# A change to a kernel

A Trainium2 kernel in raw Bass. Each change is traced through the code before it is run; then its result is given, and at the end why.

## The inputs

From the reference program:

~~~python
D_MODEL = 1024
BATCH = 1
SEQ = 256
DEPTH = 1
N_MIXERS = 2
RMS_EPS = 1e-5
SSD_EXPAND = 2
SSD_D_INNER = SSD_EXPAND * D_MODEL
SSD_HEADDIM = 64
SSD_N_HEADS = SSD_D_INNER // SSD_HEADDIM
SSD_N_GROUPS = 4
SSD_HEADS_PER_GROUP = SSD_N_HEADS // SSD_N_GROUPS
SSD_D_STATE = 128
SSD_D_CONV = 4
SSD_CHUNK = 128
SSD_GN = SSD_N_GROUPS * SSD_D_STATE
SSD_CONV_DIM = SSD_D_INNER + 2 * SSD_GN
SSD_IN_DIM = SSD_D_INNER + SSD_CONV_DIM + SSD_N_HEADS
DA_HEAD_DIM = 64
DA_N_HEADS = D_MODEL // (2 * DA_HEAD_DIM)
DA_Q_BLOCK = 128
MEM_LEN = 256
XA_N_HEADS = 4
XA_HEAD_DIM = D_MODEL // XA_N_HEADS
N_EXPERTS = 32
TOP_K = 4
D_FF = D_MODEL
SWIGLU_LIMIT = 7.0
SWIGLU_ALPHA = 1.702
MOE_BLOCK = 256
N_SSD_LAYERS = (DEPTH + N_MIXERS - 1) // N_MIXERS
N_DA_LAYERS = DEPTH // N_MIXERS
kernel_name = 'hybrid_ssd_diffattn_memxattn_moe'
~~~

The reference program's inputs, by name, type and shape:

~~~text
x: float32 [1, 256, 1024]
mem: float32 [1, 256, 1024]
mixer_norm: float32 [1, 1024]
xattn_norm: float32 [1, 1024]
mem_norm: float32 [1, 1024]
ffn_norm: float32 [1, 1024]
ssd_w_in: float32 [1, 1024, 5152]
ssd_conv_w: float32 [1, 4, 3072]
ssd_conv_b: float32 [1, 3072]
ssd_dt_bias: float32 [1, 32]
ssd_a_log: float32 [1, 32]
ssd_d: float32 [1, 32]
ssd_norm: float32 [1, 2048]
ssd_w_out: float32 [1, 2048, 1024]
da_w_qkv: float32 [0, 1024, 3072]
da_lambda_q1: float32 [0, 64]
da_lambda_k1: float32 [0, 64]
da_lambda_q2: float32 [0, 64]
da_lambda_k2: float32 [0, 64]
da_subln: float32 [0, 128]
da_w_o: float32 [0, 1024, 1024]
xa_w_q: float32 [1, 1024, 1024]
xa_w_kv: float32 [1, 1024, 2048]
xa_w_o: float32 [1, 1024, 1024]
moe_w_router: float32 [1, 1024, 32]
moe_b_router: float32 [1, 32]
moe_w_gate_up: float32 [1, 32, 1024, 2048]
moe_b_gate_up: float32 [1, 32, 2048]
moe_w_down: float32 [1, 32, 1024, 1024]
moe_b_down: float32 [1, 32, 1024]
final_norm: float32 [1024]
~~~

## The kernel

This version passes the check below. Parts that the changes do not touch are left out, as marked.

~~~python
from contextlib import ExitStack
import concourse.bass as bass
from concourse import mybir
F32 = mybir.dt.float32
F32R = mybir.dt.float32r
I32 = mybir.dt.int32
U32 = mybir.dt.uint32
ALU = mybir.AluOpType
ACT = mybir.ActivationFunctionType
AX_X = mybir.AxisListType.X
ds = bass.ds
P = 128
SEQ = 256
TC = SEQ // P
D = 1024
KD = D // P
# ... lines 17 to 20 left out
XH, XHD = 4, 256
NE, TOPK = 32, 4
SLOTS = 64
# ... lines 24 to 26 left out
PAIRS = NE // 2
# ... lines 28 to 31 left out
WP = 4096
EP = 2048
GP, DP = 4, 2
# ... lines 35 to 37 left out
def build(nc, x, mem, mixer_norm, xattn_norm, mem_norm, ffn_norm, w_in, conv_w, conv_b, dt_bias, a_log,
          d_skip, ssd_norm, w_out, xa_w_q, xa_w_kv, xa_w_o, w_router, b_router, w_gate_up, b_gate_up,
          w_down, b_down, final_norm, out):
    with ExitStack() as ctx:
        def sb(name, shape, dt=F32):
            return ctx.enter_context(nc.sbuf_tensor(name, shape, dt))
        def sem(name):
            return ctx.enter_context(nc.semaphore(name))
# ... lines 46 to 49 left out
        wring, wring_at = big("wring", 3 * WP)
# ... lines 51 to 53 left out
        def part(base, first, end, r=None, **sizes):
            v = base[:, first:end]
            return v.rearrange(r, **sizes) if r else v
# ... lines 57 to 94 left out
        qT = part(ring, 6144, 8192, r="p (k s) -> p k s", k=KD)
# ... lines 96 to 98 left out
        pr = part(sq, 0, 2048, r="p (t h m) -> p t h m", t=TC, h=XH)
        prT = part(mid, 4096, 6144, r="p (h c s) -> p h c s", h=XH, c=2)
# ... lines 101 to 106 stand in the diff
        sg = part(wring, 6400, 6912, r="p (j h s) -> p j h s", j=4, h=2)
        bdn = part(wring, 7168, 8192)
        g_fin = part(wring, 7168, 8192)
        xn = part(wring, 0, 2048, r="p (t n) -> p t n", t=TC)
        gus = part(wring, 2048, 3072)
        gu = part(wring, 3072, 4096, r="p (a j h s) -> p a j h s", a=2, j=4, h=2)
        yg = part(wring, 2048, 4096, r="p (t n) -> p t n", t=TC)
        ysb = sb("ysb", [P, 512])
        state = ysb
        diag, above = part(lo_ring, 3840, 3968), part(lo_ring, 3968, 4096)
        cst = sb("cst", [P, 4, P])
        ident, tri, stri, ones = (cst[:, n, :] for n in range(4))
        wdt_f, wdt_at = big("wdt", KD * HEADS)
        wdt = part(wdt_f, 0, KD * HEADS, r="p (k h) -> p k h", k=KD)
# ... lines 121 to 123 left out
        wrt = sb("wrt", [P, KD, NE])
# ... lines 125 to 129 left out
        eps = sb("eps", [P, 1])
        warm = sb("warm", [P, 1])
        nrm = sb("nrm", [P, 6, 2])
        rst = sb("rst", [P, 6, 2])
# ... lines 134 to 153 left out
        iota_i = sb("iota_i", [P, 2 * SLOTS], I32)
        iota = sb("iota", [P, 2 * SLOTS])
# ... lines 156 to 158 left out
        col = sb("col", [P, 3])
        cnt = sb("cnt", [P, 3])
# ... lines 161 to 174 stand in the diff
                             "nt_act", "dt_ps", "dt_e", "dt_s", "da_ok", "ac_ps", "u_ps", "conv_done",
                             "silu_done", "z_ps", "z_done", "xs_ps", "xs_done", "bt_ps", "bt_sb", "dec_in",
                             "dec_ok"))
        acx_ok, rall_ok, l_ok, diag_ok = sem("acx_ok"), sem("rall_ok"), sem("l_ok"), sem("diag_ok")
        (prep_ps, cb_ok, exp_ok, mt_ok, main_ps, st_ok, xde_ok, y_read, u_ok, ssu_ok, kv_ps,
         kv_sb, stdu, un_ok, ut_ps, ut_hi, ut_lo, wo_ps, h_ok) = (
            sem(n) for n in ("prep_ps", "cb_ok", "exp_ok", "mt_ok", "main_ps", "st_ok",
                             "xde_ok", "y_read", "u_ok", "ssu_ok", "kv_ps", "kv_sb", "stdu", "un_ok", "ut_ps",
                             "ut_hi", "ut_lo", "wo_ps", "h_ok"))
        (q_ps, q_sb, sc_ps, nmax, pexp, pn_ok, pT_ps, pT_sb, pv_ps, pv_sb) = (
            sem(n) for n in ("q_ps", "q_sb", "sc_ps", "nmax", "pexp", "pn_ok", "pT_ps", "pT_sb", "pv_ps",
                             "pv_sb"))
# ... lines 187 to 206 stand in the diff
        pieces += [cols(w_in, 0, DI + 512 * n) for n in range(4)]
        pieces += [cols(w_in, 0, 512 * n) for n in range(4)]
# ... lines 209 to 215 left out
        KV_BANK = (0, 1, 0, 1, 0, 1, 3, 7)
# ... lines 217 to 264 left out
        def dn_w(s):
            return slot(GP + s).rearrange("p (k n) -> p k n", k=4)
        def dn_last(n):
            return gu_slot(n).rearrange("p (k n) -> p k n", k=4)
        gu_dram = w_gate_up.rearrange("e (s p k) n -> e s p k n", p=P, k=2)
        dn_dram = w_down.rearrange("e (s p k) n -> e s p k n", p=P, k=4)
# ... lines 271 to 273 left out
        def load_down(sp, e, s):
            sp.dma_start(dn_w(s), dn_dram[e, s, :, :, :]).then_inc(d_ready[s], 16)
        block = ctx.enter_context(nc.Block())
        @block.sync
        def _(sp):
# ... lines 279 to 317 left out
            sp.wait_ge(sums_ok, 1)
# ... lines 319 to 324 left out
            def reload_down(e, i, c):
                for s in range(DP):
                    sp.wait_ge(dn_used, 2 * DP * i + (DP * (c - 1) + s + 1))
                    load_down(sp, e, s)
            reload_gate_up(2, 0, 2)
            with sp.Fori(0, PAIRS - 4, 1) as i:
# ... lines 331 to 335 left out
                reload_gate_up(e + 2, 0, e + 2)
            sp.wait_ge(cnt_ps, 1)
# ... lines 338 to 344 stand in the diff
                sp.wait_ge(dn_used, DP * NE)
                with sp.Fori(0, EXTRA_PAIRS, 1) as q:
                    for c in range(2):
                        e = sp.value_load(lst_i[0:1, ds(2 * q + (16 + c), 1)], min_val=0, max_val=NE - 1)
                        reload_gate_up(e, q, NE + c)
# ... lines 350 to 356 stand in the diff
        @block.gpsimd
        def _(pool):
# ... lines 359 to 363 left out
            nc.gpsimd.memset(eps[:, :], EPS)
            nc.gpsimd.memset(ident, 0.0)
            settle(nc.gpsimd.memset(cst[:, 1:4, :], 1.0))
            nc.gpsimd.affine_select(out=ident, in_=ident, compare_op=ALU.not_equal, fill=1.0, base=0,
# ... lines 368 to 372 left out
            settle(nc.gpsimd.iota(iota_i[:, :], pattern=[[0, 2], [1, SLOTS]], base=1, channel_multiplier=0))
            for chunk in range(CHUNKS):
                r = slice(NE * chunk, NE * (chunk + 1))
# ... lines 376 to 383 left out
            for c in range(TC):
                nc.gpsimd.tensor_tensor(rall[:, c, :, :], by8[:, :].unsqueeze(2).to_broadcast([P, HPG, P]),
                                        acx[:, c, :].unsqueeze(1).to_broadcast([P, HPG, P]),
                                        ALU.mult).then_inc(rall_ok, 1)
        @block.tensor
        def _(pe):
            mm, tr = nc.tensor.matmul, nc.tensor.transpose
# ... lines 391 to 396 left out
            tr(ps[7][:, 128:176], rows_b[0:48, :], ident[0:48, 0:48]).then_inc(par_ps, 1)
# ... lines 398 to 441 left out
            def split_tokens(n, t, bank, x_hl, k0=0, ks=range(KD), start=True, stop=True):
                xh, xl = x_hl
                for k in ks:
                    if k % 4 == 0:
                        pe.wait_ge(wl_ok, 2 * SPLIT.index(n) + k // 4 + 1)
# ... lines 447 to 452 left out
            def split_T(n, banks, x_hl, done, guard):
                for b in range(2):
                    guard(b)
                    for m in range(2):
                        for k in range(KD):
                            if k % 4 == 0:
                                pe.wait_ge(wl_ok, 2 * SPLIT.index(n) + k // 4 + 1)
# ... lines 460 to 535 left out
            def keys_values(quarter):
# ... lines 537 to 539 left out
                bank = ps[KV_BANK[i]]
                if 2 <= i < 6 and quarter % 2 == 0:
                    pe.wait_ge(kv_sb, i - 1)
                if i < 4:
                    m = quarter % 2
                    dst, c0 = bank[:, SEQ * m:SEQ * (m + 1)], (2 * half + m) * P
                    for k in range(KD):
                        if k % 4 == 0:
                            pe.wait_ge(wl_ok, 2 * SPLIT.index(n) + k // 4 + 1)
# ... lines 549 to 552 left out
                else:
                    rows = slice(P * half, P * (half + 1))
                    for k in range(4 * (quarter % 2), 4 * (quarter % 2) + 4):
                        if k % 4 == 0:
                            pe.wait_ge(wl_ok, 2 * SPLIT.index(n) + k // 4 + 1)
# ... lines 558 to 618 left out
            for n, t in ((0, 0), (1, 0), (0, 1), (1, 1)):
                split_tokens(W_OUT + 2 + n, t, 4 + 2 * n + t, (uTh, uTl), k0=KD, start=False).then_inc(wo_ps, 1)
# ... lines 621 to 624 left out
            def queries(b, m, ks):
                for k in ks:
                    if k % 4 == 0:
                        pe.wait_ge(wl_ok, 2 * SPLIT.index(W_Q) + k // 4 + 1)
# ... lines 629 to 638 left out
            for b in range(2):
                queries(b, 1, range(KD)).then_inc(q_ps, 1)
# ... lines 641 to 684 left out
            for half in range(2):
                pe.wait_ge((hT_act, hT_dve)[half], 2)
                for j in range(4):
                    last = mm(ps[0][NE * j:NE * (j + 1), 0:SEQ], wrt[:, 4 * half + j, :], xr[:, 4 * half + j, :],
# ... lines 689 to 691 left out
            for t in range(TC):
                last = mm(ps[2][:, NE * t:NE * (t + 1)], lgT[:, P * t:P * (t + 1)], sel[:, :], start=True, stop=True)
            last.then_inc(lg_ps, 1)
            for t in range(TC):
                for n in range(2):
                    last = mm(ps[4 + 2 * n + t][:, :], ident, h[:, t, 512 * n:512 * (n + 1)], start=True, stop=True)
            last.then_inc(sums_ok, 1)
            pe.wait_ge(mask_ok, 1)
            mm(ps[1][:, 0:NE], stri, mask[:, 0, :], start=True, stop=True)
            mm(ps[1][:, NE:2 * NE], stri, mask[:, 1, :], start=True, stop=False)
            mm(ps[1][:, NE:2 * NE], ones, mask[:, 0, :], start=False, stop=True).then_inc(rank_ps, 1)
            G_BANK, D_BANK = 3, 2
            def first_gather():
                for half in range(2):
                    for m in range(4):
                        k = 4 * (m // 2) + 2 * half + m % 2
                        for t in range(TC):
                            last = mm(ps[(D_BANK, G_BANK)[half]][:, P * m:P * (m + 1)], xn[:, t, P * k:P * (k + 1)],
                                      onehot[:, t, :, :], start=t == 0, stop=t == TC - 1)
                    last.then_inc((first_ps, gath_b)[half], 1)
            def gather_half(i, pair, half):
# ... lines 713 to 716 left out
                for m in range(4):
                    k = 4 * (m // 2) + 2 * half + m % 2
                    for t in range(TC):
                        last = mm(ps[G_BANK][:, P * m:P * (m + 1)], xn[:, t, P * k:P * (k + 1)],
                                  onehot[:, t, :, :], start=t == 0, stop=t == TC - 1)
                last.then_inc((gath_a, gath_b)[half], 1)
            def scatter_transpose(i, c):
                pe.wait_ge(scat_ok, 2 * i + c)
                for t in range(TC):
                    last = tr(ps[D_BANK][:, P * t:P * (t + 1)], scat[:, t, :], ident)
                last.then_inc(st_ps, 1)
            def gate_up(i, c):
                for s in range(GP):
                    if s % 2 == 0:
                        pe.wait_ge((xsa_ok, xsb_ok)[s // 2], i + (c // 2 + 1))
                    n = GP * (c % 2) + s
                    pe.wait_ge(g_ready[n], 16 * i + 16 * (c // 2 + 1))
                    w = gu_w(n)
                    for kk in range(2):
                        m = 4 * (s // 2) + 2 * kk + s % 2
                        for a in range(2):
                            for half in range(2):
                                c0 = 1024 * a + 512 * half
                                last = mm(ps[a][SLOTS * half:SLOTS * (half + 1), :], xs[:, m, c % 2, :],
                                          w[:, kk, c0:c0 + 512], start=s + kk == 0, stop=s + kk == GP)
                    last.then_inc(gu_used, 1)
            def transposes(i, c):
                pe.wait_ge(gus_act, 2 * i + (c + 1))
                pe.wait_ge(gus_dve, 2 * i + (c + 1))
                for a in range(2):
                    for j in range(4):
# ... lines 748 to 785 stand in the diff
                    gather_half(i, 1, 1)
            def biases_and_list():
                pe.wait_ge(gate_ok, 1)
                for t in range(TC):
                    last = tr(ps[D_BANK][0:NE, P * t:P * (t + 1)], gate[:, t, :], ident)
                last.then_inc(gT_ps, 1)
                pe.wait_ge(gT_ok, 1)
                pe.wait_ge(ld_bdn, 16)
                for n in range(2):
                    for t in range(TC):
                        mm(ps[4 + 2 * n + t][:, :], scatT[0:NE, P * t:P * (t + 1)],
                           bdn[0:NE, 512 * n:512 * (n + 1)], start=False, stop=True, skip_group_check=True)
                pe.wait_ge(mask4_ok, 1)
                for t in range(TC):
                    last = mm(ps[D_BANK][:, 256:257], mask4[:, t, :], ones[:, 0:1], start=t == 0, stop=t == TC - 1)
                last.then_inc(cnt_ps, 1)
                pe.wait_ge(val_ok, 1)
                mm(ps[D_BANK][:, 258:259], stri, cnt[:, 0:1], start=True, stop=True).then_inc(pos_ps, 1)
                pe.wait_ge(pick_ok, 1)
                mm(ps[D_BANK][0:1, 272:288], col[:, 0:1], pick[:, :], start=True, stop=True)
                mm(ps[D_BANK][0:1, 288:304], col[:, 1:2], pick[:, :], start=True, stop=True)
                mm(ps[D_BANK][0:1, 304:305], cnt[:, 0:1], ones[:, 0:1], start=True, stop=True).then_inc(lst_ps, 1)
# ... lines 808 to 811 left out
            gate_up(0, 0)
            transposes(0, 0)
            with pe.Fori(0, MIDDLE, 1) as i:
                regular(i, 1)
                regular(i, 2, False)
            biases_and_list()
            extra = pe.value_load(lst_i[0:1, 32:33], min_val=0, max_val=MAX_EXTRA)
# ... lines 819 to 828 stand in the diff
                    gather_half(q, PAIRS, 1)
                    for c in (NE, NE + 1):
                        pe.wait_ge(gate_b, 2 * q + c)
                        pe.wait_ge(up_b, 2 * q + c)
                        gate_up(q, c)
                        transposes(q, c)
# ... lines 835 to 841 stand in the diff
                return nc.scalar.activation(out_, in_, func, **kw)
            act_.dma_start(rows_a[0:96, :], conv_w.rearrange("j (c p) -> (j c) p", p=P)).then_inc(ld_rows, 16)
            act_.dma_start(rows_a[96:120, :], conv_b.rearrange("(c p) -> c p", p=P)).then_inc(ld_rows, 16)
            for r0, v in ((0, mixer_norm), (8, xattn_norm)):
                act_.dma_start(rows_b[r0:r0 + KD, :], v.rearrange("(c p) -> c p", p=P)).then_inc(ld_rows, 16)
            def norm_stats(n, src, junk):
                for t in range(TC):
                    if n >= 2:
                        act_.wait_ge(h_ok, 4 * (n - 2) + 2 * t + 2)
                    fn(junk[:, t, :], src[:, t, :], ACT.Square, accum_out=nrm[:, n, t:t + 1])
                    act_.drain()
                    fn(nrm[:, n, t:t + 1], nrm[:, n, t:t + 1], ACT.Sqrt, bias=eps[:, 0:1],
                       scale=1.0 / D).then_inc(std, 1)
            def load_sqrt():
                fn(warm[:, 0:1], eps[:, 0:1], ACT.Sqrt)
                act_.drain()
            def norm_out(n, dst, gains, bank0=0):
                for k in range(4, KD):
                    act_.wait_ge(nt_ps, 4 * n + k // 2 + 1)
                    src = ps[bank0 + k // 2][:, SEQ * (k % 2):SEQ * (k % 2 + 1)]
                    scale = 1.0 if gains is None else parT[:, gains + k:gains + k + 1]
                    fn(dst[:, k, :], src, ACT.Copy, scale=scale).then_inc(nt_act, 1)
            def w_hi(n, half):
# ... lines 865 to 870 left out
                fn(hi, raw_, ACT.Copy).then_inc(wh_ok, 1)
# ... lines 872 to 879 left out
            fn(xz[0], xT[:, :, :], ACT.Copy).then_inc(xz_hi, 1)
            def tap(n):
# ... lines 882 to 886 left out
                for m in range(2):
                    w = convw_c + 3 * NCONV + c0 + m
                    last = fn(cv[:, n % 4, m, :], ps[2 * (p % 2) + b][:, SEQ * m:SEQ * (m + 1)], ACT.Identity,
                              scale=parT[:, w:w + 1], bias=parT[:, convb_c + c0 + m:convb_c + c0 + m + 1])
# ... lines 891 to 917 left out
            for b in range(4):
                act_.wait_ge(nt_ps, 4 + b + 1)
                for k in (2 * b, 2 * b + 1):
                    last = fn(mem_hl[0][:, k, :], ps[4 + b][:, SEQ * (k % 2):SEQ * (k % 2 + 1)], ACT.Copy,
                              scale=parT[:, g_mem + k:g_mem + k + 1])
# ... lines 923 to 933 left out
            fn(btok, ps[7][:, :].rearrange("p (g n) -> p g n", g=GROUPS), ACT.Copy).then_inc(bt_sb, 1)
# ... lines 935 to 941 left out
            def state_out(i):
                if i % 2 == 0:
                    act_.wait_ge(main_ps, i + 1)
                    fn(state[:, :], ps[6][:, :], ACT.Copy).then_inc(st_ok, 1)
            def kv_out(i):
                act_.wait_ge(kv_ps, i + 1)
                src = ps[KV_BANK[i]][:, :]
                if i < 4:
                    fn(kT[:, 2 * i:2 * i + 2, :], src.rearrange("p (m s) -> p m s", m=2),
                       ACT.Copy).then_inc(kv_sb, 1)
                else:
                    n = (i - 4) // 2
                    fn(vv[:, i % 2, 512 * n:512 * (n + 1)], src, ACT.Copy).then_inc(kv_sb, 1)
# ... lines 955 to 971 left out
            fn(rsu[:, :], ssu[:, :], ACT.Sqrt, bias=eps[:, 0:1], scale=1.0 / GW_).then_inc(stdu, 1)
# ... lines 973 to 975 left out
            def uT_out(j):
                act_.wait_ge(ut_ps, j + 1)
                for k in (2 * j, 2 * j + 1):
                    last = fn(uTh[:, k, :], ps[(j + 2) % 4][:, SEQ * (k % 2):SEQ * (k % 2 + 1)], ACT.Copy,
                              scale=parT[:, g_ssd + k:g_ssd + k + 1])
# ... lines 981 to 995 left out
            for b in range(4):
                act_.wait_ge(nt_ps, 8 + b + 1)
                for k in (2 * b, 2 * b + 1):
                    last = fn(xq[0][:, k, :], ps[4 + b][:, SEQ * (k % 2):SEQ * (k % 2 + 1)], ACT.Copy,
                              scale=parT[:, g_xa + k:g_xa + k + 1])
# ... lines 1001 to 1004 left out
            for b in range(4):
                act_.wait_ge(q_ps, b + 1)
                fn(qT[:, 2 * b:2 * b + 2, :], ps[b][:, :].rearrange("p (m s) -> p m s", m=2), ACT.Copy,
                   scale=XHD ** -0.5).then_inc(q_sb, 1)
            for hd in range(XH):
                act_.wait_ge(nmax, hd + 1)
                for t in range(TC):
                    n = 2 * hd + t
                    last = fn(pr[:, t, hd, :], ps[hd][:, SEQ * t:SEQ * (t + 1)], ACT.Exp,
                              bias=att[:, 0, n:n + 1], accum_out=att[:, 1, n:n + 1])
# ... lines 1015 to 1018 left out
            for hd in range(XH):
                act_.wait_ge(pv_ps, hd + 1)
                fn(xo[0][:, 2 * hd:2 * hd + 2, :], ps[hd][:, :].rearrange("p (m s) -> p m s", m=2),
                   ACT.Copy).then_inc(oh_ok, 1)
            w_hi(W_O + 1, 0)
            w_hi(W_O + 1, 1)
            def first_out(half):
                act_.wait_ge((first_ps, gath_b)[half], 1)
                fn(xs[:, 4 * half:4 * half + 4, :, :].rearrange("p m j c -> p (m j c)"), ps[2 + half][:, :],
                   ACT.Copy).then_inc((xsa_ok, xsb_ok)[half], 1)
            def tokens_out(i, pair, half):
                act_.wait_ge((gath_a, gath_b)[half], i + (pair + half))
                fn(xs[:, 4 * half:4 * half + 4, :, :].rearrange("p m j c -> p (m j c)"), ps[3][:, :],
                   ACT.Copy).then_inc((xsa_ok, xsb_ok)[half], 1)
            def scatter_out(i, c):
                act_.wait_ge(st_ps, 2 * i + c)
                fn(scatT[:, :], ps[2][:, 0:SEQ], ACT.Copy).then_inc(sT_ok, 1)
            def gate_out(i, c):
                act_.wait_ge(gu_used, 2 * GP * i + GP * (c + 1))
                fn(gus[:, 0:512].rearrange("p (j q) -> p j q", j=4), ps[0][:, :].rearrange("p (q j) -> p j q", j=4),
                   ACT.Copy).then_inc(gus_act, 1)
            def sigmoid(i, c):
                act_.wait_ge(lim_ok, 2 * i + (c + 1))
                fn(sg[:, :, :, :], gu[:, 0, :, :, :], ACT.Sigmoid, scale=ALPHA).then_inc(sg_ok, 1)
            def down_out(i, c):
                act_.wait_ge(dn_used, 2 * DP * i + DP * (c + 1))
                fn(ysb[:, :], ps[2][:, :], ACT.Copy).then_inc(y_ok, 1)
            def hT_out(t):
                act_.wait_ge(hT_ps, 2 * t + 1)
                fn(xr[:, 0:4, P * t:P * (t + 1)], ps[2 * t][:, :].rearrange("p (k s) -> p k s", k=4),
                   ACT.Copy).then_inc(hT_act, 1)
# ... lines 1050 to 1057 left out
            fn(nrm[:, 3, 0:1], nrm[:, 3, 0:1], ACT.Sqrt, bias=eps[:, 0:1], scale=1.0 / D).then_inc(std, 1)
# ... lines 1059 to 1062 left out
            fn(nrm[:, 3, 1:2], nrm[:, 3, 1:2], ACT.Sqrt, bias=nrm[:, 5, 1:2], scale=1.0 / D).then_inc(std, 1)
            hT_out(1)
            act_.wait_ge(rt_ps, 1)
            fn(lgT, ps[0][:, 0:SEQ], ACT.Copy).then_inc(lgT_ok, 1)
# ... lines 1067 to 1072 left out
            gate_out(0, 0)
            sigmoid(0, 0)
            def regular(i, c, gathers=True):
                scatter_out(i, c)
                gate_out(i, c)
                if gathers:
                    tokens_out(i, 1, 0)
                down_out(i, c - 1)
                sigmoid(i, c)
                if gathers:
                    tokens_out(i, 1, 1)
            with act_.Fori(0, MIDDLE, 1) as i:
                regular(i, 1)
                regular(i, 2, False)
            act_.wait_ge(gT_ps, 1)
            fn(scatT[0:NE, :], ps[2][0:NE, 0:SEQ], ACT.Copy).then_inc(gT_ok, 1)
            act_.wait_ge(lst_ok, 1)
            extra = act_.value_load(lst_i[0:1, 32:33], min_val=0, max_val=MAX_EXTRA)
# ... lines 1091 to 1099 stand in the diff
                    tokens_out(q, PAIRS, 1)
                    for c in (NE, NE + 1):
                        gate_out(q, c)
# ... lines 1103 to 1117 stand in the diff
            dve.wait_ge(cst_done, 1)
            v.tensor_scalar(iota0[:, :], iota[:, 0:NE], -1.0, None, ALU.add)
# ... lines 1120 to 1124 left out
            v.tensor_reduce(ingrp[:, :], sel[:, :].rearrange("p (g j) -> p g j", g=GROUPS), AX_X, ALU.add)
            v.tensor_reduce(by8[:, :], sel[:, :].rearrange("p (g j) -> p j g", g=GROUPS), AX_X, ALU.add)
# ... lines 1127 to 1129 left out
            def norm_chunk(n, t, dst, src, gains=None):
                dve.wait_ge(std, 2 * n + t + 1)
                v.reciprocal(rst[:, n, t:t + 1], nrm[:, n, t:t + 1])
                dve.drain()
                if gains is None:
                    v.tensor_scalar(dst[:, t, :], src[:, t, :], rst[:, n, t:t + 1], None,
                                    ALU.mult).then_inc(normed, 1)
                else:
                    v.scalar_tensor_tensor(out=dst[:, t, :].rearrange("q (k p) -> q k p", k=2),
                                           in0=src[:, t, :].rearrange("q (p k) -> q k p", k=2), scalar=rst[:, n, t:t + 1],
                                           in1=gains.rearrange("q (p k) -> q k p", k=2), op0=ALU.mult,
                                           op1=ALU.mult).then_inc(normed, 1)
            def norm_out(n, dst, gains, bank0=0):
                for k in range(4):
# ... lines 1144 to 1147 left out
                    else:
                        v.tensor_scalar(dst[:, k, :], src, parT[:, gains + k:gains + k + 1], None,
                                        ALU.mult).then_inc(nt_dve, 1)
            def w_lo(n, half):
                raw_, hi, lo_ = w_half(n, half)
                dve.wait_ge(wh_ok, 2 * SPLIT.index(n) + half + 1)
                v.tensor_tensor(lo_, raw_, hi.bitcast(F32), ALU.subtract).then_inc(wl_ok, 1)
# ... lines 1155 to 1157 left out
            dve.wait_ge(xz_hi, 1)
# ... lines 1159 to 1181 left out
            v.tensor_copy(dtT, ps[6][:, 0:SEQ]).then_inc(dtT_sb, 1)
# ... lines 1183 to 1241 left out
            def group_row(i):
                g, c = i // 2, i % 2
                v.tensor_scalar(lrow[:, i % 2, :], nacx[:, c, :], ingrp[:, g:g + 1], None, ALU.mult).then_inc(l_ok, 1)
            def sums_out():
                sums = ps[6][:, P:3 * P].rearrange("p (c l) -> p c l", c=TC)
# ... lines 1247 to 1254 left out
                v.tensor_tensor(acx[32:64, :, :], sums[32:64, :, :], hi[32:64, :, :], ALU.subtract).then_inc(acx_ok, 1)
# ... lines 1256 to 1260 left out
            for n in range(8):
# ... lines 1262 to 1271 left out
                v.tensor_tensor(by_head(yb[:, t, cs]), by_head(ps[4 + t][:, :]), spread(small[:, 2, hs]),
                                ALU.mult).then_inc(xs_done, 1)
# ... lines 1274 to 1276 left out
            v.tensor_scalar(above, tri, -1.0, 1e30, ALU.add, ALU.mult).then_inc(diag_ok, 1)
            def decays(i):
                g, c = i // 2, i % 2
                dve.wait_ge(prep_ps, i + 1)
                v.tensor_tensor(cbm[:, i % 2, :], ps[4][:, 0:P], tri, ALU.mult).then_inc(cb_ok, 1)
# ... lines 1282 to 1284 left out
            for i in range(2 * GROUPS):
                g, c = i // 2, i % 2
                gs, hs = slice(GW_ * g, GW_ * (g + 1)), slice(HPG * g, HPG * (g + 1))
                if c == 0:
                    dve.wait_ge(dec_ok, 1)
                    v.tensor_tensor(by_head(xde), by_head(xd[:, 0, gs]), spread(dec[:, 0, hs]),
                                    ALU.mult).then_inc(xde_ok, 1)
                dve.wait_ge(exp_ok, i + 1)
                dve.wait_ge(cb_ok, i + 1)
                v.scalar_tensor_tensor(out=mt[:, i % 2, :, :], in0=mt[:, i % 2, :, :], scalar=1.0,
                                       in1=cbm[:, i % 2, :].unsqueeze(1).to_broadcast([P, HPG, P]), op0=ALU.min,
                                       op1=ALU.mult).then_inc(mt_ok, 1)
# ... lines 1297 to 1303 left out
                v.tensor_tensor(yb[:, c, gs], yb[:, c, gs], ps[5][:, :], ALU.add).then_inc(y_read, 1)
# ... lines 1305 to 1308 left out
                v.tensor_tensor(yb[:, c, gs], yb[:, c, gs], zs[:, c, gs], ALU.mult).then_inc(u_ok, 1)
# ... lines 1310 to 1313 left out
            def u_norm(i):
                g, c = i // 2, i % 2
                gs = slice(GW_ * g, GW_ * (g + 1))
                v.tensor_scalar(yb[:, c, gs], yb[:, c, gs], rsu[:, i:i + 1], None, ALU.mult).then_inc(un_ok, 1)
# ... lines 1318 to 1340 left out
            def add_out(first, t, step=1):
                for n in range(2):
                    dve.wait_ge(wo_ps, first + (2 * t + n if step == 1 else t + step * n))
                    r = h[:, t, 512 * n:512 * (n + 1)]
                    v.tensor_tensor(r, r, ps[4 + 2 * n + t][:, :], ALU.add).then_inc(h_ok, 1)
# ... lines 1346 to 1365 left out
            for hd in range(XH):
# ... lines 1367 to 1369 left out
                for t in range(TC):
                    n = 2 * hd + t
                    v.tensor_scalar(pr[:, t, hd, :], pr[:, t, hd, :], att[:, 2, n:n + 1], None,
                                    ALU.mult).then_inc(pn_ok, 1)
# ... lines 1374 to 1378 left out
            for hd in range(XH):
                dve.wait_ge(oh_ok, hd + 1)
# ... lines 1381 to 1386 left out
            v.tensor_tensor(wrt[:, :, :], wrt[:, :, :], parT[:, g_rt:g_rt + KD].unsqueeze(2).to_broadcast([P, KD, NE]),
                            ALU.mult).then_inc(wrt_ok, 1)
# ... lines 1389 to 1394 left out
            def add_part(n, t):
                dve.wait_ge(wo_ps, 7 + 2 * n + t)
                r = h[:, t, 512 * n:512 * (n + 1)]
                v.tensor_tensor(r, r, ps[4 + 2 * n + t][:, :], ALU.add).then_inc(h_ok, 1)
# ... lines 1399 to 1414 left out
            v.tensor_scalar(gsum[:, :, 0], mx8[:, :, 0], -1.0, None, ALU.mult).then_inc(lmax, 1)
# ... lines 1416 to 1425 left out
            v.tensor_reduce(mask[:, :, :].rearrange("p t e -> p (t e)"), eq.rearrange("p (n x) -> p x n", n=TOPK),
                            AX_X, ALU.add).then_inc(mask_ok, 1)
# ... lines 1428 to 1431 left out
            v.tensor_reduce(gsum[:, :, 1], gate[:, :, :], AX_X, ALU.add)
            dve.drain()
            v.reciprocal(gsum[:, :, 0], gsum[:, :, 1])
            dve.wait_ge(rank_ps, 1)
            v.scalar_tensor_tensor(out=rank[:, :, 0:NE], in0=ps[1][:, 0:2 * NE].rearrange("p (t n) -> p t n", t=TC),
                                   scalar=1.0, in1=mask[:, :, :], op0=ALU.add, op1=ALU.mult)
            dve.drain()
            def one_hot(j, column):
                for t in range(TC):
                    last = v.tensor_scalar(onehot[:, t, j, :], iota[:, 0:SLOTS], rank[:, t, ds(column, 1)], None,
                                           ALU.is_equal)
                return last
            def scatter_rows(column, expert):
                for t in range(TC):
                    last = v.tensor_scalar(scat[:, t, :], iota[:, :], rank[:, t, ds(column, 1)],
                                           gate[:, t, ds(expert, 1)], ALU.is_equal, ALU.mult)
                last.then_inc(scat_ok, 1)
            def up_out(i, c):
# ... lines 1450 to 1456 stand in the diff
                    v.tensor_tensor(gu[:, a, :, :, :], ps[a][:, :].rearrange("p (j h s) -> p j h s", j=4, h=2),
                                    b4[:, a, :, :].unsqueeze(3).to_broadcast([P, 4, 2, SLOTS]),
                                    ALU.add).then_inc((gate_b, up_b)[a], 1)
                dve.drain()
                v.tensor_scalar(gu[:, 0, :, :, :], gu[:, 0, :, :, :], LIMIT, None, ALU.min).then_inc(lim_ok, 1)
                v.tensor_scalar(gu[:, 1, :, :, :], gu[:, 1, :, :, :], LIMIT, -LIMIT, ALU.min, ALU.max)
                dve.drain()
                v.scalar_tensor_tensor(out=gu[:, 1, :, :, :], in0=gu[:, 1, :, :, :], scalar=1.0,
# ... lines 1465 to 1471 stand in the diff
                            ALU.is_equal).then_inc(hot_ok, 1)
            v.tensor_tensor(gate[:, :, :], gate[:, :, :], gsum[:, :, 0].unsqueeze(2).to_broadcast([P, TC, NE]),
                            ALU.mult).then_inc(gate_ok, 1)
# ... lines 1475 to 1480 left out
            for chunk in range(1, CHUNKS):
                v.tensor_scalar(rank[:, :, NE * chunk:NE * (chunk + 1)], rank[:, :, 0:NE], -1.0 * SLOTS * chunk, None,
# ... lines 1483 to 1489 stand in the diff
                    one_hot(1, 2 * i + 3).then_inc(hot_ok, 1)
# ... lines 1491 to 1497 stand in the diff
                dve.wait_ge(pos_ps, 1)
                v.tensor_copy(cnt[:, 1:2], ps[2][:, 258:259])
                dve.drain()
                v.tensor_scalar(pick[:, :], iota0[:, 0:16], cnt[:, 1:2], cnt[:, 0:1], ALU.is_equal,
                                ALU.mult).then_inc(pick_ok, 1)
                dve.wait_ge(lst_ps, 1)
                v.tensor_scalar(lst[0:1, 0:16], ps[2][0:1, 272:288], float(DUMMY), None, ALU.add)
# ... lines 1505 to 1507 left out
            with dve.Fori(0, MIDDLE, 1) as i:
                regular(i, 1)
                regular(i, 2, False)
            overflow_list()
            dve.wait_ge(lst_ok, 1)
            extra = dve.value_load(lst_i[0:1, 32:33], min_val=0, max_val=MAX_EXTRA)
# ... lines 1514 to 1520 stand in the diff
                               for j in range(2)]
                    dve.wait_ge(gath_b, q + PAIRS)
                    one_hot(0, columns[0])
                    one_hot(1, columns[1]).then_inc(hot_ok, 1)
                    for j in range(2):
                        c = NE + j
                        expert = dve.value_load(lst_i[0:1, ds(2 * q + (16 + j), 1)], min_val=0, max_val=NE - 1)
                        dve.wait_ge(st_ps, 2 * q + c)
# ... lines 1529 to 1547 stand in the diff
        "ssd_dt_bias", "ssd_a_log", "ssd_d", "ssd_norm", "ssd_w_out", "xa_w_q", "xa_w_kv", "xa_w_o",
        "moe_w_router", "moe_b_router", "moe_w_gate_up", "moe_b_gate_up", "moe_w_down", "moe_b_down",
        "final_norm"]
def kernel(**inputs):
# ... lines 1552 to 1562 left out
    args.append(nc.dram_tensor("out", (SEQ, D), F32, kind="ExternalOutput").ap())
    build(nc, *args)
    r = run_bass_kernel_spmd(nc, [arrays], core_ids=[0])
    return r.results[0]["out"].reshape(1, SEQ, D)
~~~

## The check

Each version is built for the chip and then run in the instruction-level simulator with its race detector on. The run must end, and the outputs must be finite and agree with the reference within bounds. A version can fail by a data race, a semaphore race, a deadlock, NaN or inf, wrong values, a read of memory that it has not written, or a refusal by the build. The simulator fills memory that was never written with NaN and refuses most reads of bytes that still belong to an earlier tile. The race detector takes semaphore waits and drains, with what follows from them, as order. Queue order serves between TensorE's matmuls and transposes, except in the row-tile case below; on another engine it does not order a compute instruction's write after an earlier compute instruction's read, whatever the distance. It also counts as data races, when nothing orders them, two engines on one PSUM bank and 32-partition quadrant, reads included; two matmuls from different row tiles of one tiling mode into one bank and quadrant; and two Pool instructions in which different Q7 cores both read or both write the same 16 partitions, the cores being counted from each operand's start partition. A wait on an engine's compute instruction covers its earlier compute instructions. Most reads of SBUF or PSUM bytes last written under another tensor's name are refused, padding included.

## Change 1, to the kernel above

~~~diff
--- before.py
+++ after.py
@@ -101,6 +101,8 @@
         wslot = [part(wring, WP * s, WP * (s + 1)) for s in range(3)]
         xs = part(wring, 4096, 5120, r="p (m j s) -> p m j s", m=KD, j=2)
         act = part(wring, 5120, 5632, r="p (k s) -> p k s", k=KD)
+        act_last = part(wring, 4096, 4608, r="p (k s) -> p k s", k=KD)
+        scatT_last = part(wring, 4608, 4864)
         onehot = part(wring, 5632, 5888, r="p (t j s) -> p t j s", t=TC, j=2)
         scat = part(wring, 5888, 6144, r="p (t s) -> p t s", t=TC)
         scatT = part(wring, 6144, 6400)
@@ -161,14 +163,16 @@
         pick = sb("pick", [P, 16])
         lst = sb("lst", [1, 48])
         lst_i = sb("lst_i", [1, 48], I32)
-        ps = [ctx.enter_context(nc.psum_tensor(f"ps{b}", [P, 512], F32)) for b in range(8)]
+        ps_all = ctx.enter_context(nc.psum_tensor("ps", [P, 8 * 512], F32))
+        ps = [ps_all[:, 512 * b:512 * (b + 1)] for b in range(8)]
+        sums = ps_all[:, 4 * 512:8 * 512].rearrange("p (n t c) -> p t n c", n=2, t=TC)
         (ld_x, ld_mem, ld_rows, ld_small, ld_bg, ld_g, ld_bdn, ld_wdt, ld_wrt, cst_step, cst_done) = (
             sem(n) for n in ("ld_x", "ld_mem", "ld_rows", "ld_small", "ld_bg", "ld_g", "ld_bdn", "ld_wdt",
                              "ld_wrt", "cst_step", "cst_done"))
         w_ready = [sem(f"w_ready{s}") for s in range(3)]
         g_ready = [sem(f"g_ready{s}") for s in range(2 * GP)]
         d_ready = [sem(f"d_ready{s}") for s in range(DP)]
-        dl_ready = [sem(f"dl_ready{s}") for s in range(2 * DP)]
+        dl_ready = [sem(f"dl_ready{s}") for s in range(4 * DP)]
         (par_ps, par_sb, std, normed, nt_ps, nt_dve, nt_act, dt_ps, dt_e, dt_s, da_ok, ac_ps,
          u_ps, conv_done, silu_done, z_ps, z_done, xs_ps, xs_done, bt_ps, bt_sb, dec_in, dec_ok) = (
             sem(n) for n in ("par_ps", "par_sb", "std", "normed", "nt_ps", "nt_dve",
@@ -187,20 +191,21 @@
         (rt_ps, lmax, rexp, mask_ok, gate_ok, rank_ps, cnt_ps, val_ok, pos_ps, pick_ok, lst_ps, lst_ok) = (
             sem(n) for n in ("rt_ps", "lmax", "rexp", "mask_ok", "gate_ok", "rank_ps", "cnt_ps", "val_ok",
                              "pos_ps", "pick_ok", "lst_ps", "lst_ok"))
-        fadd, ld_gf, wh_ok, wl_ok, xz_hi, oh_ok = (
-            sem(n) for n in ("fadd", "ld_gf", "wh_ok", "wl_ok", "xz_hi", "oh_ok"))
+        ld_gf, wh_ok, wl_ok, xz_hi, oh_ok = (
+            sem(n) for n in ("ld_gf", "wh_ok", "wl_ok", "xz_hi", "oh_ok"))
         tap_ok = sem("tap_ok")
         dtT_ps, dtT_sb = sem("dtT_ps"), sem("dtT_sb")
         hT_ps, hT_act, hT_dve, wrt_ok, lgT_ok, lg_ps, mask4_ok, first_ps, lim_ok = (
             sem(n) for n in ("hT_ps", "hT_act", "hT_dve", "wrt_ok", "lgT_ok", "lg_ps", "mask4_ok", "first_ps",
                              "lim_ok"))
-        sums_ok = sem("sums_ok")
+        sums_ok, extra_ps = sem("sums_ok"), sem("extra_ps")
+        r_ok, o_last = sem("r_ok"), sem("o_last")
         hot_first, gT_ps, gT_ok = sem("hot_first"), sem("gT_ps"), sem("gT_ok")
         (hot_ok, gath_a, gath_b, xsa_ok, xsb_ok, gu_used, gus_act, gus_dve, t_ps, gate_b, up_b, sg_ok, act_ok, dn_used, y_ok,
-         scat_ok, st_ps, sT_ok, fin_ps, fsum, stdf, o_ok, ld_out) = (
+         scat_ok, st_ps, sT_ok, fin_ps, stdf, o_ok, ld_out) = (
             sem(n) for n in ("hot_ok", "gath_a", "gath_b", "xsa_ok", "xsb_ok", "gu_used", "gus_act", "gus_dve", "t_ps", "gate_b",
                              "up_b", "sg_ok", "act_ok", "dn_used", "y_ok", "scat_ok", "st_ps", "sT_ok", "fin_ps",
-                             "fsum", "stdf", "o_ok", "ld_out"))
+                             "stdf", "o_ok", "ld_out"))
         def cols(w, row0, c0):
             return w[row0:row0 + D, c0:c0 + 512].rearrange("(k p) n -> p k n", p=P)
         pieces = [cols(w_in, 0, DI + DI), cols(w_in, 0, DI + DI + 512)]
@@ -338,7 +343,10 @@
             sp.dma_start(g_fin, final_norm.partition_broadcast(P)).then_inc(ld_gf, 16)
             for n in range(2 * DP):
                 sp.wait_ge(gu_used, GP * (NE - 2) + n + 1)
-                sp.dma_start(dn_last(n), dn_dram[NE - 2 + n // DP, n % DP, :, :, :]).then_inc(dl_ready[n], 16)
+                for half in range(2):
+                    rows = slice(2 * half, 2 * half + 2)
+                    sp.dma_start(dn_last(n)[:, rows, :],
+                                 dn_dram[NE - 2 + n // DP, n % DP, :, rows, :]).then_inc(dl_ready[2 * n + half], 16)
             sp.wait_ge(lst_ok, 1)
             extra = sp.value_load(lst_i[0:1, 32:33], min_val=0, max_val=MAX_EXTRA)
             with sp.If(extra > 0):
@@ -350,7 +358,7 @@
                         reload_down(e, q, NE + c)
             for t in range(TC):
                 for n in range(2):
-                    sp.wait_ge(o_ok, 2 * t + n + 1)
+                    sp.wait_ge(*((o_last, 1) if (t, n) == (1, 1) else (o_ok, 2 * t + n + 1)))
                     c = slice(512 * n, 512 * (n + 1))
                     sp.dma_start(out[P * t:P * (t + 1), c], h[:, t, c]).then_inc(ld_out, 16)
             sp.wait_ge(ld_out, 32 * TC)
@@ -748,38 +756,66 @@
                         c0 = 512 * a + P * j
                         last = tr(ps[a][:, P * j:P * (j + 1)], gus[:, c0:c0 + P], ident)
                     last.then_inc(t_ps, 1)
-            def down(i, c, final=None):
+            def down(i, c):
                 pe.wait_ge(act_ok, 2 * i + (c + 1))
                 pe.wait_ge(sT_ok, 2 * i + (c + 1))
                 for s in range(DP):
-                    if final is not None:
-                        n = DP * final + s
-                        pe.wait_ge(dl_ready[n], 16)
-                        w = dn_last(n)
-                    else:
-                        pe.wait_ge(d_ready[s], 32 * i + 16 * (c + 1 if c < NE else c - 1))
-                        w = dn_w(s)
+                    pe.wait_ge(d_ready[s], 32 * i + 16 * (c + 1 if c < NE else c - 1))
+                    w = dn_w(s)
                     for kk in range(4):
                         k = 4 * s + kk
                         for half in range(2):
                             last = mm(ps[D_BANK][SLOTS * half:SLOTS * (half + 1), :], act[:, k, :],
                                       w[:, kk, 512 * half:512 * (half + 1)], start=k == 0, stop=k == KD - 1)
                     last.then_inc(dn_used, 1)
-            def scatter(i, c):
+            def scatter(i, c, rows=scatT):
                 pe.wait_ge(y_ok, 2 * i + (c + 1))
                 for t in range(TC):
                     for half in range(2):
                         r = slice(SLOTS * half, SLOTS * (half + 1))
-                        mm(ps[4 + 2 * half + t][:, :], scatT[r, P * t:P * (t + 1)], ysb[r, :], start=False, stop=True,
-                           skip_group_check=True)
-            def regular(i, c, gathers=True, final=None):
+                        last = mm(ps[4 + 2 * half + t][:, :], rows[r, P * t:P * (t + 1)], ysb[r, :], start=False,
+                                  stop=True, skip_group_check=True)
+                return last
+            def last_down(e, bank, tokens, quarters):
+                for q in quarters:
+                    n = 2 * DP * e + q
+                    pe.wait_ge(dl_ready[n], 16)
+                    w = dn_last(n // 2)
+                    for kk in (2 * (n % 2), 2 * (n % 2) + 1):
+                        k = 4 * (q // 2) + kk
+                        for half in range(2):
+                            last = mm(ps[bank][SLOTS * half:SLOTS * (half + 1), :], tokens[:, k, :],
+                                      w[:, kk, 512 * half:512 * (half + 1)], start=k == 0, stop=k == KD - 1)
+                    if q % 2:
+                        last.then_inc(dn_used, 1)
+            def last_experts(i):
+                scatter_transpose(i, 1)
+                pe.wait_ge(gate_b, 2 * i + 1)
+                pe.wait_ge(up_b, 2 * i + 1)
+                gate_up(i, 1)
+                pe.wait_ge(act_ok, 2 * i + 1)
+                pe.wait_ge(sT_ok, 2 * i + 1)
+                last_down(0, D_BANK, act, (0,))
+                transposes(i, 1)
+                pe.wait_ge(scat_ok, 2 * i + 2)
+                for t in range(TC):
+                    last = tr(ps[G_BANK][:, P * t:P * (t + 1)], scat[:, t, :], ident)
+                last.then_inc(st_ps, 1)
+                last_down(0, D_BANK, act, (1, 2, 3))
+                pe.wait_ge(sT_ok, 2 * i + 2)
+                pe.wait_ge(act_ok, 2 * i + 2)
+                last_down(1, G_BANK, act_last, (0, 1))
+                scatter(i, 0)
+                last_down(1, G_BANK, act_last, (2, 3))
+                scatter(i, 1, scatT_last).then_inc(fin_ps, 1)
+            def regular(i, c, gathers=True):
                 scatter_transpose(i, c)
                 pe.wait_ge(gate_b, 2 * i + c)
                 pe.wait_ge(up_b, 2 * i + c)
                 gate_up(i, c)
                 if gathers:
                     gather_half(i, 1, 0)
-                down(i, c - 1, final)
+                down(i, c - 1)
                 transposes(i, c)
                 scatter(i, c - 1)
                 if gathers:
@@ -819,10 +855,7 @@
             with pe.Fori(MIDDLE, PAIRS - 1, 1) as i:
                 regular(i, 1)
                 regular(i, 2, False)
-            regular(PAIRS - 1, 1, False, 0)
-            scatter_transpose(PAIRS - 1, 2)
-            down(PAIRS - 1, 1, 1)
-            scatter(PAIRS - 1, 1)
+            last_experts(PAIRS - 1)
             with pe.If(extra > 0):
                 with pe.Fori(0, EXTRA_PAIRS, 1) as q:
                     gather_half(q, PAIRS, 0)
@@ -835,7 +868,7 @@
                         scatter_transpose(q, c + 1)
                         down(q, c)
                         scatter(q, c)
-            tr(ps[0][:, 0:P], ident, ident).then_inc(fin_ps, 1)
+                tr(ps[0][:, 0:P], ident, ident).then_inc(extra_ps, 1)
         @block.scalar
         def _(act_):
             def fn(out_, in_, func, **kw):
@@ -1091,9 +1124,16 @@
             with act_.Fori(MIDDLE, PAIRS - 1, 1) as i:
                 regular(i, 1)
                 regular(i, 2, False)
-            regular(PAIRS - 1, 1, False)
-            scatter_out(PAIRS - 1, 2)
-            down_out(PAIRS - 1, 1)
+            def last_down_out(i, c, bank):
+                act_.wait_ge(dn_used, 2 * DP * i + DP * (c + 1))
+                fn(ysb[:, :], ps[bank][:, :], ACT.Copy).then_inc(y_ok, 1)
+            scatter_out(PAIRS - 1, 1)
+            gate_out(PAIRS - 1, 1)
+            act_.wait_ge(st_ps, NE)
+            fn(scatT_last[:, :], ps[3][:, 0:SEQ], ACT.Copy).then_inc(sT_ok, 1)
+            sigmoid(PAIRS - 1, 1)
+            last_down_out(PAIRS - 1, 0, 2)
+            last_down_out(PAIRS - 1, 1, 3)
             with act_.If(extra > 0):
                 with act_.Fori(0, EXTRA_PAIRS, 1) as q:
                     tokens_out(q, PAIRS, 0)
@@ -1103,15 +1143,17 @@
                         sigmoid(q, c)
                         scatter_out(q, c + 1)
                         down_out(q, c)
+                act_.wait_ge(extra_ps, 1)
             load_sqrt()
             act_.wait_ge(fin_ps, 1)
             for t in range(TC):
-                for n in range(2):
-                    fn(xn[:, t, 512 * n:512 * (n + 1)], ps[4 + 2 * n + t][:, :], ACT.Square,
-                       accum_out=nrm[:, 4 + t, n:n + 1]).then_inc(fsum, 1)
-                act_.wait_ge(fadd, t + 1)
-                fn(rst[:, 4, t:t + 1], rst[:, 4, t:t + 1], ACT.Sqrt, bias=eps[:, 0:1],
+                fn(xn[:, t, :].rearrange("p (n c) -> p n c", n=2), sums[:, t, :, :], ACT.Square,
+                   accum_out=nrm[:, 4 + t, 0:1])
+                act_.drain()
+                fn(rst[:, 4, t:t + 1], nrm[:, 4 + t, 0:1], ACT.Sqrt, bias=eps[:, 0:1],
                    scale=1.0 / D).then_inc(stdf, 1)
+            act_.wait_ge(r_ok, 1)
+            fn(h[:, 1, 512:1024], yg[:, 1, 512:1024], ACT.Copy, scale=rst[:, 5, 1:2]).then_inc(o_last, 1)
         @block.vector
         def _(dve):
             v = nc.vector
@@ -1450,7 +1492,7 @@
                 dve.wait_ge(gu_used, 2 * GP * i + GP * (c + 1))
                 v.tensor_copy(gus[:, 512:1024].rearrange("p (j q) -> p j q", j=4),
                               ps[1][:, :].rearrange("p (q j) -> p j q", j=4)).then_inc(gus_dve, 1)
-            def swiglu(i, c, expert):
+            def swiglu(i, c, expert, out=act):
                 b4 = bguT[:, ds(expert * 16, 16)].rearrange("p (a h j) -> p a j h", a=2, h=2)
                 for a in range(2):
                     dve.wait_ge(t_ps, 4 * i + (2 * c + a + 1))
@@ -1465,7 +1507,7 @@
                                        in1=gu[:, 0, :, :, :], op0=ALU.add, op1=ALU.mult)
                 dve.drain()
                 dve.wait_ge(sg_ok, 2 * i + (c + 1))
-                v.tensor_tensor(act[:, :, :].rearrange("p (h j) s -> p j h s", h=2), gu[:, 1, :, :, :],
+                v.tensor_tensor(out[:, :, :].rearrange("p (h j) s -> p j h s", h=2), gu[:, 1, :, :, :],
                                 sg[:, :, :, :], ALU.mult).then_inc(act_ok, 1)
             v.tensor_tensor(onehot[:, :, :, :], iota[:, 0:SLOTS].unsqueeze(1).unsqueeze(1).to_broadcast([P, TC, 2, SLOTS]),
                             rank[:, :, 0:2].unsqueeze(3).to_broadcast([P, TC, 2, SLOTS]),
@@ -1483,7 +1525,7 @@
                                 ALU.add)
             up_out(0, 0)
             swiglu(0, 0, 0)
-            def regular(i, c, gathers=True):
+            def regular(i, c, gathers=True, out=act):
                 if gathers:
                     dve.wait_ge(gath_b, i + 1)
                     one_hot(0, 2 * i + 2)
@@ -1491,7 +1533,7 @@
                 dve.wait_ge(st_ps, 2 * i + c)
                 scatter_rows(2 * i + c, 2 * i + c)
                 up_out(i, c)
-                swiglu(i, c, 2 * i + c)
+                swiglu(i, c, 2 * i + c, out)
             def overflow_list():
                 dve.wait_ge(cnt_ps, 1)
                 v.tensor_tensor(cnt[:, 0:1], ps[2][:, 256:257], col[:, 2:3], ALU.is_gt).then_inc(val_ok, 1)
@@ -1514,7 +1556,7 @@
             with dve.Fori(MIDDLE, PAIRS - 1, 1) as i:
                 regular(i, 1)
                 regular(i, 2, False)
-            regular(PAIRS - 1, 1, False)
+            regular(PAIRS - 1, 1, False, act_last)
             with dve.If(extra > 0):
                 with dve.Fori(0, EXTRA_PAIRS, 1) as q:
                     columns = [dve.value_load(lst_i[0:1, ds(2 * q + j, 1)], min_val=0, max_val=DUMMY)
@@ -1529,19 +1571,19 @@
                         scatter_rows(columns[j], expert)
                         up_out(q, c)
                         swiglu(q, c, expert)
+                dve.wait_ge(extra_ps, 1)
             dve.wait_ge(ld_gf, 16)
+            dve.wait_ge(fin_ps, 1)
             for t in range(TC):
-                for n in range(2):
-                    dve.wait_ge(fsum, 2 * t + n + 1)
-                    if n == 1:
-                        v.tensor_tensor(rst[:, 4, t:t + 1], nrm[:, 4 + t, 0:1], nrm[:, 4 + t, 1:2],
-                                        ALU.add).then_inc(fadd, 1)
-                    v.tensor_tensor(yg[:, t, 512 * n:512 * (n + 1)], ps[4 + 2 * n + t][:, :],
-                                    g_fin[:, 512 * n:512 * (n + 1)], ALU.mult)
+                v.tensor_tensor(yg[:, t, :].rearrange("p (n c) -> p n c", n=2), sums[:, t, :, :],
+                                g_fin.rearrange("p (n c) -> p n c", n=2), ALU.mult)
+            for t in range(TC):
                 dve.wait_ge(stdf, t + 1)
-                v.reciprocal(rst[:, 5, t:t + 1], rst[:, 4, t:t + 1])
+                r = v.reciprocal(rst[:, 5, t:t + 1], rst[:, 4, t:t + 1])
+                if t == 1:
+                    r.then_inc(r_ok, 1)
                 dve.drain()
-                for n in range(2):
+                for n in range(2 - t):
                     v.tensor_scalar(h[:, t, 512 * n:512 * (n + 1)], yg[:, t, 512 * n:512 * (n + 1)],
                                     rst[:, 5, t:t + 1], None, ALU.mult).then_inc(o_ok, 1)
 _INS = ["x", "mem", "mixer_norm", "xattn_norm", "mem_norm", "ffn_norm", "ssd_w_in", "ssd_conv_w", "ssd_conv_b",
~~~

### Trace

1. Hunks in order.
 - Views `act_last` (wring 4096:4608) and `scatT_last` (4608:4864), both over `xs` (4096:5120).
 - One PSUM tensor `ps_all`; `ps[b]` become slices; `sums` views banks 4 to 7 as `p t n c`. `dl_ready` grows from 4 to 8.
 - Semaphores `fadd`, `fsum` go; `extra_ps`, `r_ok`, `o_last` arrive.
 - SP: each last down slot loads as two halves; the last output waits on `o_last`.
 - PE: `down` loses `final`; `scatter` takes `rows`; `last_down` and `last_experts` arrive; `fin_ps` moves onto the last scatter; `extra_ps` is raised inside the If.
 - ACT: unrolled tail with `last_down_out`; `extra_ps` wait; squares over two banks; one last output quarter.
 - DVE: `swiglu` takes `out`; `extra_ps` wait; the gains product waits for `fin_ps` alone; the last quarter of `h` goes to ACT.

2. `ps_all` holds 8 × 512 fp32 = 16 KiB per partition, exactly PSUM's size, as the eight tensors did. In `sums`, index (n, t) starts at 2048 + 1024n + 512t, which is bank 4 + 2n + t, the bank `scatter` writes. `sums[:, t, :, :]` is [P, 2, 512] over banks 4 and 6 (t=0) or 5 and 7 (t=1). The local `sums` in `sums_out` belongs to that function only. The mapping closes.

3. Last down weights. SP waits `gu_used >= GP * (NE - 2) + n + 1`, 121 to 124. Expert 30 uses gate-up slots 0 to 3 (its `c` is 2), so reading slot n ends at 121 + n. `last_down(0, ...)` has n = 0..3, slots 0, 0, 1, 1; `last_down(1, ...)` has n = 4..7, slots 2, 2, 3, 3. For q=1: kk = 2, 3 and k = 2, 3. For q=3: k = 6, 7. `start` falls at k=0 and `stop` at k=7. Each DMA has its own semaphore and reaches 16 once. Closed.

4. Can the tail deadlock? With i = 15, `scatter_transpose(15, 1)` waits `scat_ok` 31 and raises `st_ps` to 31. ACT's `scatter_out` raises `sT_ok` to 31. `gate_up` brings `gu_used` to 128; `gate_out` and `up_out` wait for 8·15 + 8 = 128. PE then runs quarter 0 (`act_ok` 31, `sT_ok` 31), and `transposes` waits 32 on `gus_act` and `gus_dve`, both raised without further help from PE. DVE's `regular(15, 1, False, act_last)` waits `st_ps` 31 and writes `scat`, raising `scat_ok` to 32, before `up_out`. PE transposes `scat` into bank 3, `st_ps` = 32. ACT waits `st_ps, NE`, then writes `scatT_last` (`sT_ok` 32), then the sigmoid. DVE's `t_ps` need is 60 + 2 + 1 + 1 = 64, met earlier. No cycle.

5. Down and scatter counts. Experts 0 to 29 leave `dn_used` at 60. Odd quarters raise it to 62 and 64. `last_down_out(15, 0, 2)` waits 60 + 2 = 62; the second waits 64. `scatter(15, 0)` needs `y_ok` 31 and precedes quarters (2, 3) of expert 31, so `dn_used` 64 follows its reads of `ysb`; the second `ysb` write is safe. `scatter(15, 1, scatT_last)` waits `y_ok` 32. Closed.

6. Does `scatT_last` or `act_last` overwrite live `xs`? Their writers wait `st_ps` 32 and `t_ps` 64, both raised on PE behind `gate_up(15, 1)`, the last reader of `xs` before the overflow. TensorE queue order is accepted between these matmuls and transposes, and a wait on TensorE's transposes covers its earlier matmuls. Both are views of `wring`, so the tensor name does not change. Bank 3's previous reader is `tokens_out`, whose `xsb_ok` the gate-up matmuls await. Closed.

7. Overflow branch. PE gathers into bank 3 after `scatter(15, 1)`, which waited `y_ok` 32, so ACT's read of bank 3 is finished. `scatter_transpose(q, c + 1)` wants `scat_ok` 2q + 33, and `down` wants `d_ready` 32q + 16·31, consistent with 30 loads before it. `extra_ps` is raised on PE after the last scatter, and ACT and DVE both wait for it inside their own If. The same register decides all three. Closed.

8. The final phase, ACT: `act_.wait_ge(fin_ps, 1)`, then for t=0 the Square reads `sums[:, 0, :, :]`, banks 4 and 6, all partitions. Its first outgoing signal is `stdf`, on the Sqrt after the drain.

9. The final phase, DVE: `dve.wait_ge(ld_gf, 16)`, `dve.wait_ge(fin_ps, 1)`, then `v.tensor_tensor(yg[:, t, :]..., sums[:, t, :, :], ...)` for t=0 and t=1, reading banks 4 and 6, then 5 and 7. Is anything making one engine wait for the other? Formerly `dve.wait_ge(fsum, 2 * t + n + 1)` placed each DVE read after ACT's Square of that bank. That line and `fsum` are gone. DVE's first `stdf` wait stands in the second loop, after both products. ACT's next wait on DVE, `r_ok`, stands after both squares. With an overflow, `extra_ps` is a common release from PE and orders nothing between them either.

10. Could both being reads excuse it? The Trainium skill's PSUM page counts ScalarE-read with VectorE-read on one bank × quadrant as a collision and says that colliding readers mostly get wrong data; the check counts reads too. Both operands cover all four quadrants of the same banks. The pair is unordered on every schedule. This is a failure.

11. Remaining places. `yg` (2048:4096) overwrites `gus` and `gu`: PE read `gus` before `fin_ps`, and DVE's last read of `gu` leads through `act_ok` to PE and back through `fin_ps`. ACT's last copy waits `r_ok`, whose reciprocal follows the product that wrote `yg[:, 1, ...]` and is the writer of `rst[:, 5, 1:2]`. `o_ok` ends at 3 (two for t=0, one for t=1); SP asks for 1, 2, 3 by way of (0,0), (0,1), (1,0), then `o_last` 1. Drains precede each use of `nrm` and `rst` on its own engine. These close.

12. Weighing. Operand shapes are legal and no wait lacks its increment, so neither a build refusal nor a hang is indicated ahead. The tail of experts is ordered soundly. The removed `fsum` wait leaves ACT's Square and DVE's gains product on banks 4 and 6 with only `fin_ps` in common, then possibly on 5 and 7. The forecast is a PSUM bank conflict reported as a data race.

Verdict before the run: it fails with a data race (chance of passing: 3 in 100).

### Result

The version failed with a data race.

~~~text
PsumBankConflict: PSUM bank conflict (core 0): Activation READ(ps) and the earlier DVE READ(ps) both use PSUM bank 4, partitions 0-31, and nothing orders them: the earlier instruction is DVE instruction #696 and engine Activation is only synchronized with DVE instructions through #695.
Prior Instruction I-5200 : DVE TensorTensor wait:S[fin_ps]>=1 out=[dt.float32@wring_set+2048:[[12288, 128], [1, 1024]]] in=[dt.float32@ps_set+2048:[[4096, 128], [1024, 2], [1, 512]], dt.float32@wring_set+7168:[[12288, 128], [1, 1024]]] op=AluOpType.mult 
Current Instruction I-4062 : ACT Activation wait:S[fin_ps]>=1 out=[dt.float32@wring_set:[[12288, 128], [1, 1024]], dt.float32@nrm_set+8:[[12, 128], [1, 1]]] in=[dt.float32@ps_set+2048:[[4096, 128], [1024, 2], [1, 512]], 0, 1, 0] func=ActivationFunctionType.Square 
~~~

## Trying a fix

Steps 9 and 10 found this fault. DVE instruction #696 is the gains product and the Activation is the `Square`, both for t=0; both wait only for `fin_ps`, and offset 2048 is bank 4. The existing `stdf` must order each product after its `Square`.

~~~diff
--- before.py
+++ after.py
@@ -1576,8 +1576,8 @@
             dve.wait_ge(fin_ps, 1)
             for t in range(TC):
+                dve.wait_ge(stdf, t + 1)
                 v.tensor_tensor(yg[:, t, :].rearrange("p (n c) -> p n c", n=2), sums[:, t, :, :],
                                 g_fin.rearrange("p (n c) -> p n c", n=2), ALU.mult)
             for t in range(TC):
-                dve.wait_ge(stdf, t + 1)
                 r = v.reciprocal(rst[:, 5, t:t + 1], rst[:, 4, t:t + 1])
                 if t == 1:
~~~

Each `stdf` increment follows the drain behind its `Square`, so banks 4 and 6, then 5 and 7, pass from ACT to DVE. While DVE reads the first pair, ACT can only be on the second. The reciprocals keep their order behind the moved waits. ACT raises both counts before it waits for `r_ok`, so no cycle arises. A later fault hidden by this one is the remaining risk, and a small one. Chance of passing: 93 in 100.

The patched version passed the check.

The run confirms that ordering each product behind its `Square` clears the reported conflict, with none hidden behind it; nothing ran on a chip. In the cause, "both wait only for `fin_ps`" is too narrow: the product also stands behind `dve.wait_ge(ld_gf, 16)`. The patch is a cure. It gives up the product's start on `fin_ps` and its overlap with the `Sqrt` of the same t. `stdf` is not the only signal that could serve: a count raised on the `Square` itself, as `fsum` was, would order the same reads without the `Sqrt`; that was not run.

## Why change 1 failed

The deciding rule, in the check's statement, is that two engines on one PSUM bank and quadrant conflict when nothing orders them, reads included. In the starting kernel `dve.wait_ge(fsum, 2 * t + n + 1)` kept the same pair of reads apart; the change deleted it. The Trainium skill's PSUM page reports an error and mostly wrong data when such reads overlap, so the output on a chip would likely be wrong (not run).

The trace in hindsight. The forecast was right. Steps 9 and 10 decided it: the deleted `fsum` wait and the collision of two reads. Step 2 had banks 4 and 6, as the printed operand shows. Three slips, without effect. Step 1 says that the gains product waits for `fin_ps` alone, but `dve.wait_ge(ld_gf, 16)` stands before it too, as step 9 has it. Step 7 says "The same register decides all three", but PE, ACT and DVE each do their own `value_load(lst_i[0:1, 32:33], ...)`; one memory element decides. Step 11 puts the last reads of `gus` and `gu` before `fin_ps`; in the overflow branch they come after it, and `extra_ps` covers them. The other counts recompute: `gu_used` 121 to 124 and 128, `t_ps` 64, `dn_used` 62 and 64, `o_ok` 3. The patched version leaves the expert tail, `act_last` and `scatT_last` as the change wrote them, so its pass supports steps 3 to 6. It supports step 7 only if the inputs take the overflow branch.

To carry over. When a change deletes a wait between two engines that use PSUM, check whether that wait also kept them off the same bank and quadrant, since accesses there by two engines that nothing orders count as a conflict, reads included.
